# A change to a kernel

A Trainium2 kernel in raw Bass. Each change is traced through the code before it is run; then its result is given, and at the end why.

## The inputs

From the reference program:

~~~python
D_MODEL = 1024
BATCH = 1
SEQ = 256
DEPTH = 2
GRID_W = 64
CTX_LEN = 256
ROPE_THETA = 10000.0
NORM_EPS = 1e-6
NEG_INF = -1e30
BLOCK = 128
WINDOW = 128
A_HEADS = 8
A_KV_HEADS = 2
A_HEAD_DIM = 64
B_HEADS = 4
B_QK_DIM = 64
B_V_DIM = 2 * B_QK_DIM
A_Q_W = A_HEADS * A_HEAD_DIM
A_KV_W = A_KV_HEADS * A_HEAD_DIM
B_QK_W = B_HEADS * 2 * B_QK_DIM
B_V_W = B_HEADS * B_V_DIM
AB_Q_W = A_Q_W + B_QK_W
AB_IN_W = AB_Q_W + 2 * A_KV_W + B_QK_W + B_V_W
AB_OUT_W = A_Q_W + B_V_W
C_HEADS = 16
C_Q_LORA = 384
C_KV_LORA = 256
C_NOPE = 64
C_ROPE = 32
C_V = 64
C_IN_W = C_Q_LORA + C_KV_LORA + C_ROPE
C_OUT_W = C_HEADS * C_V
FFN_HIDDEN = ((8 * D_MODEL + 3 * 256 - 1) // (3 * 256)) * 256
N_EVEN = (DEPTH + 1) // 2
N_ODD = DEPTH // 2
F32 = jnp.float32
DEPTH_2 = 1
HGRN_HEADS = 4
HGRN_DK = 128
HGRN_DV = 128
HGRN_WIDTH = HGRN_HEADS * HGRN_DK
HGRN_CHUNK = 64
SGU_GROUPS = 4
SGU_CHUNK = 128
SGU_WIDTH = 512
SGU_GROUP_DIM = SGU_WIDTH // SGU_GROUPS
N_EXPERTS = 16
EXPERT_FF = 2048
def setup_inputs(seed=0):
    out = dict(first_inputs(seed))
    for name, value in second_inputs(seed + 1).items():
        if name != "x":
            out[name + "_2"] = value
    return out
def setup_inputs(seed=0):
    import zlib
    import numpy as np
    out = dict(_drawn_inputs(seed))
    spreads = {}
    factors = {'ab_sink': 8.0,
     'diff_lambda': 2.82,
     'diff_subln_g': 2.972,
     'mla_q_norm_g': 8.0,
     'mla_kv_norm_g': 3.647,
     'ctx_2': 6.524,
     'c_ctx_2': 8.0,
     'ada_b_2': 2.875,
     'norm_mix_w_2': 3.489,
     'norm_ffn_w_2': 3.742,
     'hgrn_lb_logits_2': 8.0,
     'hgrn_norm_w_2': 8.0,
     'sgu_norm_w_2': 6.056,
     'sgu_b_2': 6.521}
    for name, (base, spread) in spreads.items():
        noise = np.random.default_rng([zlib.crc32(name.encode()), seed]).standard_normal(out[name].shape)
        drawn = base * np.exp(spread * noise) if base else spread * noise
        out[name] = jnp.asarray(drawn.astype(out[name].dtype))
    for name, factor in factors.items():
        out[name] = (out[name] * factor).astype(out[name].dtype)
    return out
~~~

## The kernel

This version passes the check below. Parts that the changes do not touch are left out, as marked.

~~~python
import math
from contextlib import ExitStack
import concourse.bass as bass
import numpy as np
from concourse import mybir
ALU = mybir.AluOpType
ACT = mybir.ActivationFunctionType
F32 = mybir.dt.float32
U8 = mybir.dt.uint8
AX_X = mybir.AxisListType.X
P = 128
D = 1024
KD = D // P
TX = 256
T2 = 2 * TX
# ... lines 16 to 26 left out
LAM_INIT = 0.8 - 0.6 * math.exp(0.0)
# ... lines 28 to 30 left out
NE, EF, CAP = 16, 2048, 32
LEVELS = [64, 32, 16, 8, 4, 2, 1]
SLOTS = 6
SLOT = 4096
# ... lines 35 to 50 stand in the diff
               ("ada_b2", 48), ("norm_g", 64), ("norm_mix", 8), ("norm_ffn", 8),
               ("final", 8), ("subln", 1), ("q_norm", 3), ("kv_norm", 2), ("lb", 16), ("hgrn_norm", 4)):
# ... lines 53 to 55 left out
def tables():
    f = np.zeros((P, TAB_W), np.float32)
    def put(name, a):
        o, w = FT[name]
        f[:a.shape[0], o:o + a.shape[1]] = a
    put("ident", np.eye(P, dtype=np.float32))
    put("ones", np.ones((P, P), np.float32))
    def rope(dim):
        t = np.arange(TX)
        axis = dim // 2
# ... lines 66 to 71 left out
        for half in (0, 2 * q):
# ... lines 73 to 85 left out
    put("perm_c", pc)
    q = np.arange(TX)[:, None]
# ... lines 88 to 96 stand in the diff
    m = []
    for s in LEVELS:
# ... lines 99 to 114 left out
class Signal:
    def __init__(self, sem):
        self.sem, self.planned = sem, 0
    def plan(self, n):
# ... lines 119 to 125 stand in the diff
            return es.enter_context(nc.sbuf_tensor(name, shape, dt))
        def sem(name):
            return es.enter_context(nc.semaphore(name))
        ring = sb("ring", [P, SLOTS, SLOT])
        X = sb("X", [P, KD, T2])
        H = sb("H", [P, KD, T2])
        AR = sb("AR", [P, 15360])
# ... lines 133 to 135 left out
        MOD = sb("MOD", [P, 3, 48, 2])
        AMP = sb("AMP", [P, 3, 2, KD, 2])
        GATE = sb("GATE", [P, 2, 2, KD, 2])
        RS = sb("RS", [P, T2])
# ... lines 140 to 142 left out
        LAM = sb("LAM", [P, 8])
        LB = sb("LB", [P, 6, 8])
        SGS = sb("SGS", [P, 16])
        RTR = sb("RTR", [P, 72])
        ps = es.enter_context(nc.psum_tensor("ps", [P, BANKS, 512], F32))
        def ft(name, n=None, p=P):
            o, w = FT[name]
            return FTAB[0:p, o:o + (n or w)]
        def vec(name, i=0, n=1):
            return VEC[:, VT[name] + i:VT[name] + i + n]
        ident, ones = ft("ident"), ft("ones")
        def ar(off, *dims):
            n = int(np.prod(dims))
            a = AR[:, off:off + n]
            if len(dims) == 1:
                return a
            names = "abc"[:len(dims)]
            return a.rearrange(f"p ({' '.join(names)}) -> p {' '.join(names)}", **dict(zip(names, dims)))
        small_loaded = sem("small_loaded")
        slot_loaded = [sem(f"slot_loaded{i}") for i in range(SLOTS)]
        weights_used = sem("weights_used")
        bank_full = [sem(f"bank_full{i}") for i in range(BANKS)]
        bank_free = [sem(f"bank_free{i}") for i in range(BANKS)]
        out_written = sem("out_written")
# ... lines 167 to 174 left out
        qk_ready = sem("qk_ready")
        svsum_ready = sem("svsum_ready")
# ... lines 177 to 198 stand in the diff
        h_ready = Signal(sem("h_ready"))
        x_ready = Signal(sem("x_ready"))
# ... lines 201 to 206 left out
        jobs, job_at = [], {}
        def job(label, *dmas):
            job_at[label] = len(jobs)
            jobs.append(dmas)
        def rows(w, r0, r1, c0, c1):
            k, n = (r1 - r0) // P, c1 - c0
            return (lambda s: ring[:, s, 0:k * n].rearrange("p (k n) -> p k n", k=k),
                    w[r0:r1, c0:c1].rearrange("(k p) n -> p k n", p=P))
# ... lines 215 to 219 left out
        def ffn_jobs(l):
            w13, w2 = A["ffn_w13"][l], A["ffn_w2"][l]
            for i in range(KF // 2):
                def dst(half):
# ... lines 224 to 246 left out
        for i in range(11):
            c = [512, 1024, 1536, 0, 2048, 2560, 3072, 3584, 4096, 4608, 5120][i]
            job(("in2", i), rows(A["w_in_2"][0], 0, D, c, c + 512))
        job("branch_a", rows(A["w_branch_a_2"][0], 0, 512, 0, D))
# ... lines 251 to 257 stand in the diff
            loads[j % SLOTS] += len(dmas)
            loaded_at.append(16 * loads[j % SLOTS])
        place, takes = {}, [0] * BANKS
        owed = [0]
        def take(pe, key, fixed=False):
            b = BANKS - 1 if fixed else sum(n for n in takes[:TURN]) % TURN
            use = takes[b]
            takes[b] += 1
            place[key] = (b, use + 1)
            if use:
                pe.wait_ge(bank_free[b], use)
            return b
        def mm(out_, lhsT, rhs, start, stop, full=None):
            m = nc.tensor.matmul(out_, lhsT=lhsT, rhs=rhs, start=start, stop=stop)
            if full is not None:
                m.then_inc(bank_full[full], 1)
            elif owed[0]:
                m.then_inc(weights_used, 1)
                owed[0] -= 1
            return m
        def weights(pe, label):
            j = job_at[label]
            pe.wait_ge(slot_loaded[j % SLOTS], loaded_at[j])
            return ring[:, j % SLOTS, :]
        def used():
            owed[0] += 1
            assert owed[0] == 1
        def full_of(eng, key):
            b, use = place[key]
            eng.wait_ge(bank_full[b], use)
            return b
        def freed(eng, key):
            b, use = place[key]
            eng.wait_ge(bank_free[b], use)
        def pe_dense(pe, key, w, col, H_, T, K=KD, M=P, pre=None):
            b = take(pe, key)
            for k in range(K):
                if pre is not None:
                    pe.wait_ge(h_ready.sem, pre.h + (k + 1) * pre.halves)
                mm(ps[0:M, b, 0:T], w[:, k, col:col + M], H_[:, k, 0:T], k == 0, k == K - 1,
                   b if k == K - 1 else None)
        class Chain:
            def __init__(self, eng, own):
                self.eng, self.own, self.n = eng, own, 0
            def step(self, ins):
                self.n += 1
                ins.then_inc(self.own, 1)
                self.eng.wait_ge(self.own, self.n)
            def mark(self, ins, sig, value):
                s = sig.sem if isinstance(sig, Signal) else sig
                ins.then_inc(s, 1)
                self.eng.wait_ge(s, value)
            def free(self, ins, key):
                b, use = place[key]
                ins.then_inc(bank_free[b], 1)
                self.eng.wait_ge(bank_free[b], use)
        V = nc.vector
        S = nc.scalar
# ... lines 316 to 321 left out
        def dve_vectors(c):
# ... lines 323 to 325 left out
                c.free(V.tensor_copy(VEC[:, i * P:(i + 1) * P], ps[:, b, 0:P]), ("vec", i))
# ... lines 327 to 331 left out
            lo = [LB[:, i, :].rearrange("p (d h) -> p d h", d=2) for i in range(6)]
# ... lines 333 to 426 left out
        def act_squares(c, base, chunks, src, sq, wait):
            for k in range(chunks):
                wait(c.eng, k)
                c.mark(S.activation(sq(k), src(k), ACT.Square), squares_ready, base + k + 1)
        def pe_sums(pe, key, chunks, sq, T, wait):
            b = take(pe, key)
            for k in range(chunks):
                wait(pe, k)
                mm(ps[:, b, 0:T], ones, sq(k), k == 0, k == chunks - 1, b if k == chunks - 1 else None)
        def act_rstd(c, key, base, width, T, dst):
            b = full_of(c.eng, key)
            c.free(S.activation(dst, ps[:, b, 0:T], ACT.Ln, scale=1.0 / width, bias=ft("eps")), key)
            c.mark(S.activation(dst, dst, ACT.Exp, scale=-0.5), rstd_ready, base + 1)
# ... lines 440 to 461 left out
            def ready(self, pe):
                pe.wait_ge(h_ready.sem, self.h + KD * self.halves)
# ... lines 464 to 495 left out
        PR = ar(12288, 2, 2, 512)
        PT = ar(14336, 2, 4, P)
# ... lines 498 to 633 left out
        QK = ar(0, 14, T2)
        VA = ar(7168, 4, P)
        VB = ar(7680, 4, 512)
# ... lines 637 to 681 left out
        def dve_rope(c, i, dst, key, tmp, cos, sin, rows=P):
# ... lines 683 to 860 left out
        BC = [ar(7168, HH, T2), ar(9216, HH, T2)]
        E_, QE, KE = ar(11264, HH, TX), ar(12288, HH, TX), ar(13312, HH, TX)
# ... lines 863 to 987 left out
        def act_hgrn_scores(c):
            def raw_copies(n):
                for name, j, _, dst in beside(n):
                    b = full_of(c.eng, (name, j))
                    src = ps[:, b, 0:TX] if name != "sv" else ps[:, b, :].rearrange("p (a t) -> p a t", a=2)
# ... lines 993 to 999 left out
            for d in range(2):
                c.eng.wait_ge(qk_ready, len(LEV) + 1 + d)
                ins = S.activation(E_[:], BC[d][:, :, 0:TX], ACT.Exp)
                c.mark(ins, decay_ready, len(LEV) + 1 + d)
        def dve_hgrn_scores(c):
            def exponents(n):
# ... lines 1006 to 1008 left out
                at = s - 1 if d == 0 else s
# ... lines 1010 to 1038 left out
            for g in range(2):
                b = full_of(c.eng, ("o2", g))
                ins = V.tensor_copy(O2[:, 2 * g:2 * g + 2, :], ps[:, b, :].rearrange("p (a t) -> p a t", a=2))
                c.free(ins, ("o2", g))
        G2, U2 = X[:, 0:4, TX:T2], X[:, 4:8, TX:T2]
        SVW = BC[0][:, :, TX:T2]
# ... lines 1045 to 1058 left out
        def pe_gates(pe):
# ... lines 1060 to 1066 left out
            for g in range(2):
                pe_sums(pe, ("hsum", g), 1, lambda k: HSQ[:, g, :], 512,
                        lambda e, k: e.wait_ge(squares_ready.sem, h_sq + g + 1))
# ... lines 1070 to 1076 stand in the diff
            freed(pe, "wst")
            for t in range(2):
# ... lines 1079 to 1096 left out
        def act_gates(c):
# ... lines 1098 to 1113 left out
            S.activation(SGS[:, 0:8], SGS[:, 0:8], ACT.Exp, scale=-0.5).then_inc(svr_ready, 1)
        def dve_gates(c):
            for g in range(2):
                c.eng.wait_ge(rstd_ready.sem, h_rs + g + 1)
# ... lines 1118 to 1124 left out
            for t in range(2):
                half = SVW[:, 2 * t:2 * t + 2, :]
                if t == 0:
                    c.eng.wait_ge(gates_ready, 2)
                c.step(V.tensor_tensor(YA[:, 2 * t:2 * t + 2, :], half, half, ALU.mult))
# ... lines 1130 to 1136 stand in the diff
            for t in range(2):
                v4 = SVW[:, 2 * t:2 * t + 2, :].rearrange("p a (g c) -> p a g c", g=2)
                r = SGS[:, 4 * t:4 * t + 4].rearrange("p (a g) -> p a g", a=2).unsqueeze(3).broadcast_to([P, 2, 2, P])
                c.step(V.tensor_tensor(v4, v4, r, ALU.mult))
                half = SVW[:, 2 * t:2 * t + 2, :]
# ... lines 1142 to 1152 left out
                c.free(V.tensor_tensor(gate(8 + n), gate(8 + n), ps[:, b, 0:TX], ALU.mult), ("yb", n))
                c.mark(V.tensor_tensor(YA[:, n, :], YA[:, n, :], gate(8 + n), ALU.add), y_ready, n + 1)
            for k in range(KD):
                b = full_of(c.eng, ("y2", k))
                c.free(V.scalar_tensor_tensor(out=X[:, k, 0:TX], in0=ps[:, b, 0:TX], scalar=MOD[:, 2, 16 + k, 0:1],
                                              in1=X[:, k, 0:TX], op0=ALU.mult, op1=ALU.add), ("y2", k))
        HTOK = ar(0, 2, D)
        PICK, PICKG = ar(2048, 2, 512), ar(3072, 2, 512)
# ... lines 1161 to 1375 stand in the diff
        y_at = [ar(0, KD, T2), ar(4096, KD, T2)]
# ... lines 1377 to 1387 left out
        post1f = Post(("ffn", 1), 1, 1, 1, lambda k: yg[:, k, :], lambda k: H[:, k, 0:TX])
# ... lines 1389 to 1395 stand in the diff
        LV = ar(4480, 4, 64)
# ... lines 1397 to 1399 left out
        def _(pe):
# ... lines 1401 to 1412 left out
            pe_out(pe, "y0", "ab_out", lambda k: H[:, k, :], T2, lambda e: e.wait_ge(o_ready.sem, sub_o + 4))
# ... lines 1414 to 1437 left out
            pe_hgrn_scores(pe)
# ... lines 1439 to 1448 stand in the diff
            for j, dmas in enumerate(jobs):
                s = j % SLOTS
                if j >= SLOTS:
# ... lines 1452 to 1464 stand in the diff
                           .broadcast_to([P, 256])).then_inc(side_loaded, 16)
            pool.dma_start(SINK[:], A["ab_sink"][0:1, :].broadcast_to([P, AH])).then_inc(side_loaded, 16)
            pool.dma_start(MASKF, tab_m).then_inc(side_loaded, 16)
# ... lines 1468 to 1471 left out
            pool.dma_start(CTX2, A["ctx_2"][0].rearrange("(t p) n -> p t n", p=P)).then_inc(ctx_loaded, 16)
            for g in range(2):
# ... lines 1474 to 1482 stand in the diff
            act.dma_start(VROW, vrows).then_inc(small_loaded, 16)
            act.dma_start(FTAB[:], tab_f[:, 0:FT_W]).then_inc(small_loaded, 16)
# ... lines 1485 to 1501 left out
            pre2a.act(c, lambda e, k: freed(e, ("ctx2", k)))
            act_hgrn_in(c)
            act_hgrn_scores(c)
# ... lines 1505 to 1513 stand in the diff
            dve.wait_ge(small_loaded, SMALL)
# ... lines 1515 to 1540 left out
            dve_hgrn_scores(c)
# ... lines 1542 to 1556 stand in the diff
    from concourse import mybir as _mybir
# ... lines 1558 to 1560 left out
    tab_f, tab_m = tables()
# ... lines 1562 to 1572 left out
~~~

## The check

Each version is built for the chip and then run in the instruction-level simulator with its race detector on. The run must end, and the outputs must be finite and agree with the reference within bounds. A version can fail by a data race, a semaphore race, a deadlock, NaN or inf, wrong values, a read of memory that it has not written, or a refusal by the build. The simulator fills memory that was never written with NaN and refuses most reads of bytes that still belong to an earlier tile.

## Change 1, to the kernel above

~~~diff
--- before.py
+++ after.py
@@ -35,16 +35,14 @@
 BANKS = 8
 TURN = 7
 SMALL = 16 * 2
-JPE = 12
 FT = {}
 _at = 0
 for _n, _w in (("ident", 128), ("ones", 128), ("perm_ab", 128), ("perm_c", 128), ("cos_ab", 256), ("sin_ab", 256),
-               ("cos_c", 256), ("sin_c", 256), ("window", 512), ("slot", 32), ("eps", 1),
-               ("before", 512)):
+               ("cos_c", 256), ("sin_c", 256), ("window", 512), ("slot", 32), ("eps", 1)):
     FT[_n] = (_at, _w)
     _at += _w
 TAB_W = _at
-FT_W = FT["before"][0]
+FT_W = TAB_W
 VT = {}
 _at = 0
 for _n, _w in (("ada_b0", 48), ("ada_b1", 48), ("c", 8), ("c_ctx", 8), ("c_2", 8), ("c_ctx_2", 8),
@@ -88,9 +86,7 @@
     k = np.arange(TX)[None, :]
     win = np.where(abs(q - k) <= WINDOW, 0.0, NEG).astype(np.float32)
     put("window", np.concatenate([win[:P], win[P:]], 1))
-    bef = (k < q).astype(np.float32)
-    put("before", np.concatenate([bef[:P], bef[P:]], 1))
-    put("slot", np.tile(np.arange(CAP, dtype=np.float32), (P, 1)))
+    put("slot", np.tile(np.arange(1, CAP + 1, dtype=np.float32), (P, 1)))
     put("eps", np.full((P, 1), EPS, np.float32))
     j = np.arange(P)[:, None]
     i = np.arange(P)[None, :]
@@ -119,7 +115,7 @@
         base = self.planned
         self.planned += n
         return base
-def build(nc, A, tab_f, tab_m, vrows, out, last=99):
+def build(nc, A, tab_f, tab_m, vrows, out):
     es = ExitStack()
     with es:
         def sb(name, shape, dt=F32):
@@ -177,22 +173,22 @@
         svr_ready = sem("svr_ready")
         sv_ready = sem("sv_ready")
         y_ready = sem("y_ready")
-        rmax_ready = sem("rmax_ready")
         aff_ready = sem("aff_ready")
         pick_ready = sem("pick_ready")
         ctx_loaded = sem("ctx_loaded")
         late_loaded = sem("late_loaded")
-        xse_ready = sem("xse_ready")
+        exp_ready = sem("exp_ready")
+        sel_ready = sem("sel_ready")
+        amp_ready = sem("amp_ready")
+        fw_loaded = sem("fw_loaded")
+        square_ready = sem("square_ready")
         side_loaded = sem("side_loaded")
         gates_ready = sem("gates_ready")
         x_loaded = sem("x_loaded")
-        silu_done = sem("silu_done")
         hid_done = sem("hid_done")
-        turned = sem("turned")
-        hidt_ready = sem("hidt_ready")
         ye_ready = sem("ye_ready")
+        xt_ready = sem("xt_ready")
         fin_ready = sem("fin_ready")
-        expert_loaded = [sem(f"expert_loaded{i}") for i in range(SLOTS)]
         squares_ready = Signal(sem("squares_ready"))
         rstd_ready = Signal(sem("rstd_ready"))
         scaled_ready = Signal(sem("scaled_ready"))
@@ -251,7 +247,12 @@
         job("branch_b", rows(A["w_branch_b_2"][0], 0, 512, 0, D))
         for i in range(2):
             job(("out2", i), rows(A["w_out_2"][0], 0, D, i * 512, (i + 1) * 512))
-        NJ = len(jobs)
+        for e in range(NE):
+            for i in range(8):
+                w = A[("expert_w_gate_2", "expert_w_up_2")[i // 4]][0, e]
+                job(("gu", e, i), rows(w, (i % 4) * 256, (i % 4 + 1) * 256, 0, EF))
+            for i in range(4):
+                job(("dn", e, i), rows(A["expert_w_down_2"][0, e], i * 512, (i + 1) * 512, 0, D))
         loads = [0] * SLOTS
         loaded_at = []
         for j, dmas in enumerate(jobs):
@@ -1070,7 +1071,7 @@
             for i in range(2, 4):
                 job_chunks(7 + i, "ga", 4 * i)
             b = take(pe, "wst")
-            pe.wait_ge(late_loaded, 80)
+            pe.wait_ge(late_loaded, 64)
             for g in range(4):
                 m = nc.tensor.transpose(ps[:, b, g * P:(g + 1) * P], WS[:, g, :], ident)
             m.then_inc(bank_full[b], 1)
@@ -1130,7 +1131,7 @@
                 ins = V.reduce_sum(SGS[:, 4 * t:4 * t + 4],
                                    YA[:, 2 * t:2 * t + 2, :].rearrange("p a (g c) -> p (a g) c", g=2), axis=AX_X)
                 (c.mark(ins, svsum_ready, 1) if t else c.step(ins))
-            c.eng.wait_ge(late_loaded, 80)
+            c.eng.wait_ge(late_loaded, 64)
             b = full_of(c.eng, "wst")
             c.free(V.tensor_copy(WST[:], ps[:, b, :].rearrange("p (g t) -> p g t", g=4)), "wst")
             c.eng.wait_ge(svr_ready, 1)
@@ -1161,215 +1162,282 @@
         XS = ar(4096, KD, NE * CAP)
         SGT = ar(8192, 4, TX)
         YE = ar(9216, 4, D)
-        SELR = ar(9216, NE, P)
-        AFT = ar(13312, TX)
-        EQ = ar(13824, TX)
-        BEFORE = ar(14336, 2, TX)
+        AFT, LEFT, HIT = ar(9216, TX), ar(9472, TX), ar(9728, TX)
+        OVER, EVEN, TOP = ar(9984, TX), ar(10240, TX), ar(10496, 4, 8)
+        PLACE, CNT = ar(10528, 4, 8), ar(10560, 8)
+        DIAG = ar(10752, KD, P)
+        GT, HS, HT = ar(13312, 512), ar(13824, 512), ar(14336, 4, P)
         RW = ar(14848, KD, NE)
-        GT, HS, HT = ar(13312, 512), ar(13824, 512), ar(14336, 4, P)
-        XSE = ar(14848, 2, KD, CAP)
+        FLAT = H[:].rearrange("p k t -> p (k t)")
+        XT = FLAT[:, 0:2 * D].rearrange("p (t n) -> p t n", t=2)
+        OUT = FLAT[:, 2 * D:4 * D].rearrange("p (t n) -> p t n", t=2)
+        GFR, FWR = X[:, 0:4, TX:T2], X[:, 4:8, TX:T2]
         AFF, RANK, RST = RTR[:, 0:32], RTR[:, 32:64], RTR[:, 64:72]
         aff3, rank3 = (a.rearrange("p (t e) -> p t e", t=2) for a in (AFF, RANK))
+        def pe_xs(pe, g):
+            pe.wait_ge(pick_ready, 1 if g == 0 else 2)
+            for half in range(2):
+                b = take(pe, ("xs", g, half))
+                for k in range(4):
+                    for t in range(2):
+                        mm(ps[:, b, k * P:(k + 1) * P], HTOK[:, t, (4 * half + k) * P:(4 * half + k + 1) * P],
+                           PICK[:, t, g * P:(g + 1) * P], t == 0, t == 1, b if k == 3 and t == 1 else None)
+        def act_xs(c, g):
+            for half in range(2):
+                b = full_of(c.eng, ("xs", g, half))
+                c.free(S.activation(XS[:, 4 * half:4 * half + 4, g * P:(g + 1) * P],
+                                    ps[:, b, :].rearrange("p (k s) -> p k s", k=4), ACT.Copy), ("xs", g, half))
         def pe_route(pe, pre):
-            pre.ready(pe)
+            b = take(pe, "logits")
+            for k in range(KD):
+                pe.wait_ge(h_ready.sem, pre.h + k + 1)
+                mm(ps[0:NE, b, 0:TX], RW[:, k, :], H[:, k, 0:TX], k == 0, k == KD - 1, b if k == KD - 1 else None)
+            def tokens(t, g):
+                b = take(pe, ("htok", t, g))
+                for k in range(4):
+                    m = nc.tensor.transpose(ps[:, b, k * P:(k + 1) * P], H[:, 4 * g + k, t * P:(t + 1) * P], ident)
+                m.then_inc(bank_full[b], 1)
+            tokens(0, 0)
+            b = take(pe, "rt")
+            freed(pe, "logits")
             for t in range(2):
-                b = take(pe, ("rt", t))
-                for k in range(KD):
-                    mm(ps[:, b, 0:NE], H[:, k, t * P:(t + 1) * P], RW[:, k, :], k == 0, k == KD - 1,
-                       b if k == KD - 1 else None)
-            for t in range(2):
-                for g in range(2):
-                    b = take(pe, ("htok", t, g))
-                    for k in range(4):
-                        m = nc.tensor.transpose(ps[:, b, k * P:(k + 1) * P], H[:, 4 * g + k, t * P:(t + 1) * P], ident)
-                    m.then_inc(bank_full[b], 1)
+                m = nc.tensor.transpose(ps[:, b, t * NE:(t + 1) * NE], AFT[0:NE, t * P:(t + 1) * P], ident[0:NE, 0:NE])
+            m.then_inc(bank_full[b], 1)
+            tokens(0, 1)
+            tokens(1, 0)
+            tokens(1, 1)
             pe.wait_ge(aff_ready, 1)
             b = take(pe, "aft")
             for t in range(2):
                 m = nc.tensor.transpose(ps[0:NE, b, t * P:(t + 1) * P], aff3[:, t, :], ident)
             m.then_inc(bank_full[b], 1)
-            freed(pe, "aft")
-            for i in range(NE // 2):
-                b = take(pe, ("abc", i))
-                for a in range(2):
-                    mm(ps[:, b, a * TX:(a + 1) * TX], SELR[0:NE, 2 * i + a, :], AFT[0:NE, :], True, True, b if a else None)
-            pe.wait_ge(pick_ready, 1)
-            for k in range(KD):
-                b = take(pe, ("xs", k))
+            pe.wait_ge(sel_ready, 1)
+            b = take(pe, "rank")
+            for t in range(2):
+                m = nc.tensor.transpose(ps[:, b, t * NE:(t + 1) * NE], HIT[0:NE, t * P:(t + 1) * P], ident[0:NE, 0:NE])
+            m.then_inc(bank_full[b], 1)
+            freed(pe, ("htok", 1, 1))
+            pe_xs(pe, 0)
+        def act_route(c):
+            b = full_of(c.eng, ("htok", 0, 0))
+            c.free(S.activation(HTOK[:, 0, 0:512], ps[:, b, :], ACT.Copy), ("htok", 0, 0))
+            freed(c.eng, "rt")
+            S.activation(AFF, AFF, ACT.Exp).then_inc(exp_ready, 1)
+            for t, g in ((0, 1), (1, 0), (1, 1)):
+                b = full_of(c.eng, ("htok", t, g))
+                c.free(S.activation(HTOK[:, t, g * 512:(g + 1) * 512], ps[:, b, :], ACT.Copy), ("htok", t, g))
+            act_xs(c, 0)
+        def dve_route(c):
+            b = full_of(c.eng, "logits")
+            c.free(V.tensor_copy(AFT[0:NE, :], ps[0:NE, b, 0:TX]), "logits")
+            b = full_of(c.eng, "rt")
+            logits = ps[:, b, 0:2 * NE].rearrange("p (t e) -> p t e", t=2)
+            c.step(V.reduce_max(RST[:, 0:2], logits, axis=AX_X))
+            c.free(V.tensor_tensor(aff3, logits, RST[:, 0:2].unsqueeze(2).broadcast_to([P, 2, NE]), ALU.subtract), "rt")
+            c.eng.wait_ge(exp_ready, 1)
+            c.step(V.reduce_sum(RST[:, 2:4], aff3, axis=AX_X))
+            c.step(V.reciprocal(RST[:, 4:6], RST[:, 2:4]))
+            c.mark(V.tensor_tensor(aff3, aff3, RST[:, 4:6].unsqueeze(2).broadcast_to([P, 2, NE]), ALU.mult),
+                   aff_ready, 1)
+            c.step(V.memset(CNT[0:NE, :], 0.0))
+            one = ft("ones", 1, NE).broadcast_to([NE, TX])
+            aff, left, hit, over, even = (a[0:NE, :] for a in (AFT, LEFT, HIT, OVER, EVEN))
+            b = full_of(c.eng, "aft")
+            c.free(V.tensor_copy(aff, ps[0:NE, b, 0:TX]), "aft")
+            src = aff
+            for i in range(4):
+                c.step(V.max(TOP[0:NE, i, :], src))
+                if i < 3:
+                    low = TOP[0:NE, i, 7:8]
+                    c.step(V.scalar_tensor_tensor(out=hit, in0=aff, scalar=low, in1=one, op0=ALU.is_ge, op1=ALU.mult,
+                                                  accum_out=CNT[0:NE, i + 1:i + 2]))
+                    c.step(V.scalar_tensor_tensor(out=left, in0=src, scalar=low, in1=src, op0=ALU.is_lt, op1=ALU.mult))
+                    src = left
+            at = PLACE[0:NE, :, :]
+            c.step(V.tensor_tensor(at, ft("slot", 8, NE).unsqueeze(1).broadcast_to([NE, 4, 8]),
+                                   CNT[0:NE, 0:4].unsqueeze(2).broadcast_to([NE, 4, 8]), ALU.add))
+            c.step(V.scalar_tensor_tensor(out=at, in0=at, scalar=float(CAP), in1=TOP[0:NE, :, :], op0=ALU.is_gt,
+                                          op1=ALU.max))
+            least = CNT[0:NE, 4:5]
+            c.step(V.tensor_reduce(least, at.rearrange("p a b -> p (a b)"), axis=AX_X, op=ALU.min))
+            c.step(V.scalar_tensor_tensor(out=over, in0=aff, scalar=least, in1=one, op0=ALU.is_gt, op1=ALU.mult,
+                                          accum_out=CNT[0:NE, 5:6]))
+            c.step(V.tensor_scalar(CNT[0:NE, 6:7], CNT[0:NE, 5:6], -1.0, float(CAP), ALU.mult, ALU.add))
+            c.step(V.tensor_scalar(even, aff, least, None, ALU.is_equal))
+            c.step(V.tensor_tensor_scan(left, one, even, 0.0, ALU.mult, ALU.add))
+            c.step(V.scalar_tensor_tensor(out=even, in0=left, scalar=CNT[0:NE, 6:7], in1=even, op0=ALU.is_le,
+                                          op1=ALU.mult))
+            c.step(V.tensor_tensor(over, over, even, ALU.add))
+            c.step(V.tensor_tensor_scan(left, one, over, 0.0, ALU.mult, ALU.add))
+            c.mark(V.tensor_tensor(hit, left, over, ALU.mult), sel_ready, 1)
+            b = full_of(c.eng, "rank")
+            c.free(V.tensor_copy(RANK, ps[:, b, 0:2 * NE]), "rank")
+            n = 0
+            for lo, hi in ((0, 4), (4, NE)):
                 for t in range(2):
-                    mm(ps[:, b, :], HTOK[:, t, k * P:(k + 1) * P], PICK[:, t, :], t == 0, t == 1, b if t else None)
-            for g in range(4):
-                b = take(pe, ("sgt", g))
-                for t in range(2):
-                    m = nc.tensor.transpose(ps[:, b, t * P:(t + 1) * P], PICKG[:, t, g * P:(g + 1) * P], ident)
-                m.then_inc(bank_full[b], 1)
-        def act_route(c):
-            for t in range(2):
-                for g in range(2):
-                    b = full_of(c.eng, ("htok", t, g))
-                    c.free(S.activation(HTOK[:, t, g * 512:(g + 1) * 512], ps[:, b, :], ACT.Copy), ("htok", t, g))
-            c.eng.wait_ge(rmax_ready, 1)
-            for t in range(2):
-                b = place[("rt", t)][0]
-                c.free(S.activation(aff3[:, t, :], ps[:, b, 0:NE], ACT.Exp, bias=RST[:, 2 + t:3 + t],
-                                    accum_out=RST[:, 4 + t:5 + t]), ("rt", t))
-            for k in range(KD):
-                b = full_of(c.eng, ("xs", k))
-                c.free(S.activation(XS[:, k, :], ps[:, b, :], ACT.Copy), ("xs", k))
-            for g in range(4):
-                b = full_of(c.eng, ("sgt", g))
-                c.free(S.activation(SGT[:, g, :], ps[:, b, 0:TX], ACT.Copy), ("sgt", g))
-        def dve_route(c):
-            for t in range(2):
-                b = full_of(c.eng, ("rt", t))
-                c.step(V.reduce_max(RST[:, t:t + 1], ps[:, b, 0:NE], axis=AX_X))
-            c.mark(V.tensor_scalar(RST[:, 2:4], RST[:, 0:2], -1.0, None, ALU.mult), rmax_ready, 1)
-            c.step(V.tensor_copy(SELR[0:NE, :, :], ident[0:NE, 0:NE].unsqueeze(2).broadcast_to([NE, NE, P])))
-            for t in range(2):
-                freed(c.eng, ("rt", t))
-            c.step(V.reciprocal(RST[:, 6:8], RST[:, 4:6]))
-            c.mark(V.tensor_tensor(aff3, aff3, RST[:, 6:8].unsqueeze(2).broadcast_to([P, 2, NE]), ALU.mult),
-                     aff_ready, 1)
-            b = full_of(c.eng, "aft")
-            c.free(V.tensor_copy(AFT[0:NE, :], ps[0:NE, b, 0:TX]), "aft")
-            for i in range(NE // 2):
-                b = full_of(c.eng, ("abc", i))
-                for a in range(2):
-                    for t in range(2):
-                        e = 2 * i + a
-                        mine = aff3[:, t, e:e + 1]
-                        others = ps[:, b, a * TX:(a + 1) * TX]
-                        c.step(V.scalar_tensor_tensor(out=EQ, in0=others, scalar=mine, in1=BEFORE[:, t, :],
-                                                      op0=ALU.is_equal, op1=ALU.mult))
-                        ins = V.scalar_tensor_tensor(out=EQ, in0=others, scalar=mine, in1=EQ, op0=ALU.is_gt, op1=ALU.add,
-                                                     accum_out=rank3[:, t, e:e + 1])
-                        (c.free(ins, ("abc", i)) if a and t else c.step(ins))
-            for t in range(2):
-                p3 = PICK[:, t, :].rearrange("p (e s) -> p e s", e=NE)
-                c.step(V.tensor_tensor(p3, ft("slot").unsqueeze(1).broadcast_to([P, NE, CAP]),
-                                       rank3[:, t, :].unsqueeze(2).broadcast_to([P, NE, CAP]), ALU.is_equal))
+                    p3 = PICK[:, t, :].rearrange("p (e s) -> p e s", e=NE)[:, lo:hi, :]
+                    ins = V.tensor_tensor(p3, ft("slot").unsqueeze(1).broadcast_to([P, hi - lo, CAP]),
+                                          rank3[:, t, lo:hi].unsqueeze(2).broadcast_to([P, hi - lo, CAP]), ALU.is_equal)
+                    (c.mark(ins, pick_ready, n + 1) if t else c.step(ins))
+                n += 1
             for t in range(2):
                 p3 = PICK[:, t, :].rearrange("p (e s) -> p e s", e=NE)
                 g3 = PICKG[:, t, :].rearrange("p (e s) -> p e s", e=NE)
                 ins = V.tensor_tensor(g3, p3, aff3[:, t, :].unsqueeze(2).broadcast_to([P, NE, CAP]), ALU.mult)
-                (c.mark(ins, pick_ready, 1) if t else c.step(ins))
-        w_gate, w_up, w_down = A["expert_w_gate_2"][0], A["expert_w_up_2"][0], A["expert_w_down_2"][0]
-        GB, UB, TB, DB = 0, 2, 4, 6
-        def sp_experts(sp):
-            with sp.Fori(0, NE) as e:
-                for j in range(JPE):
-                    s = (NJ + j) % SLOTS
-                    if j < 8:
-                        w = (w_gate, w_up)[j // 4]
-                        src = w[bass.ds(e, 1), (j % 4) * 256:(j % 4 + 1) * 256, :].rearrange("a (k p) n -> p (a k) n", p=P)
-                        dst = ring[:, s, :].rearrange("p (k n) -> p k n", k=2)
-                    else:
-                        src = w_down[bass.ds(e, 1), (j - 8) * 512:(j - 7) * 512, :].rearrange("a (k p) n -> p (a k) n", p=P)
-                        dst = ring[:, s, :].rearrange("p (k n) -> p k n", k=4)
-                    sp.wait_ge(weights_used, e * JPE + (NJ + j - SLOTS + 1))
-                    sp.dma_start(dst, src).then_inc(expert_loaded[s], 16)
-        def pe_experts(pe):
-            for b in range(BANKS):
-                pe.wait_ge(bank_free[b], takes[b])
-            assert owed[0] == 0
-            with pe.Fori(0, NE // 4) as g:
-                for q in range(4):
-                    par = q % 2
-                    pe.wait_ge(xse_ready, g * 4 + (q + 1))
-                    for half, bank in ((0, GB), (1, UB)):
-                        for i in range(4):
-                            j = 4 * half + i
-                            s = (NJ + j) % SLOTS
-                            pe.wait_ge(expert_loaded[s], (g * 4 + q) * 32 + 16 * (j // SLOTS + 1))
-                            w = ring[:, s, :].rearrange("p (k n) -> p k n", k=2)
-                            for kk in range(2):
-                                k = 2 * i + kk
-                                for t in range(4):
-                                    m = nc.tensor.matmul(ps[32 * t:32 * t + 32, bank + par, :], lhsT=XSE[:, par, k, :],
-                                                         rhs=w[:, kk, t * 512:(t + 1) * 512], start=k == 0, stop=k == 7)
-                            m.then_inc(weights_used, 1)
-                    pe.wait_ge(hid_done, g * 4 + (q + 2))
-                    for i in range(4):
-                        m = nc.tensor.transpose(ps[:, TB + par, i * P:(i + 1) * P], HS[:, i * P:(i + 1) * P], ident)
-                    m.then_inc(turned, 1)
-                    pe.wait_ge(hidt_ready, g * 4 + (q + 1))
-                    for i in range(4):
-                        j = 8 + i
-                        s = (NJ + j) % SLOTS
-                        pe.wait_ge(expert_loaded[s], (g * 4 + q) * 32 + 16 * (j // SLOTS + 1))
-                        w = ring[:, s, :].rearrange("p (k n) -> p k n", k=4)
-                        for cc in range(4):
-                            for t in range(4):
-                                m = nc.tensor.matmul(ps[32 * t:32 * t + 32, DB + par, 0:TX], lhsT=HT[:, cc, 32 * i:32 * i + 32],
-                                                     rhs=w[:, cc, t * TX:(t + 1) * TX], start=i + cc == 0, stop=i + cc == 6)
-                        m.then_inc(weights_used, 1)
-        def act_experts(c):
-            c.step(S.activation(SGS[:, 8:9], ft("eps"), ACT.Silu))
-            with c.eng.Fori(0, NE // 4) as g:
-                for q in range(4):
-                    par = q % 2
-                    c.eng.wait_ge(weights_used, (g * 4 + q) * JPE + (NJ + 4))
-                    c.eng.wait_ge(hid_done, g * 4 + (q + 1))
-                    S.activation(GT, ps[:, GB + par, :], ACT.Silu).then_inc(silu_done, 1)
-                    c.eng.wait_ge(turned, g * 4 + (q + 1))
-                    S.activation(HT.rearrange("p a b -> p (a b)"), ps[:, TB + par, :], ACT.Copy).then_inc(hidt_ready, 1)
-        def dve_experts(c):
-            for k in range(KD):
-                freed(c.eng, ("xs", k))
-            for q in range(2):
-                c.mark(V.tensor_copy(XSE[:, q, :, :], XS[:, :, q * CAP:(q + 1) * CAP]), xse_ready, q + 1)
-            V.memset(SGS[:, 9:10], 0.0).then_inc(hid_done, 1)
-            with c.eng.Fori(0, NE // 4) as g:
-                for q in range(4):
-                    par = q % 2
-                    c.eng.wait_ge(silu_done, g * 4 + (q + 1))
-                    c.eng.wait_ge(weights_used, (g * 4 + q) * JPE + (NJ + 8))
-                    V.tensor_tensor(HS, GT, ps[:, UB + par, :], ALU.mult).then_inc(hid_done, 1)
-                    if q < 2:
-                        src = XS[:, :, bass.ds(g * (4 * CAP) + (q + 2) * CAP, CAP)]
-                    else:
-                        src = XS[:, :, bass.ds((g * (4 * CAP) + (q + 2) * CAP) % (NE * CAP), CAP)]
-                    V.tensor_copy(XSE[:, par, :, :], src).then_inc(xse_ready, 1)
-                    c.eng.wait_ge(weights_used, (g * 4 + q) * JPE + (NJ + 12))
-                    for t in range(4):
-                        dst = YE[32 * q:32 * q + 32, bass.ds(g, 1), t * TX:(t + 1) * TX].rearrange("p a n -> p (a n)")
-                        ins = V.tensor_copy(dst, ps[32 * t:32 * t + 32, DB + par, 0:TX])
-                    ins.then_inc(ye_ready, 1)
-        OUT = ar(0, 2, D)
-        def pe_combine(pe):
-            pe.wait_ge(ye_ready, NE)
-            for k in range(KD):
-                b = take(pe, ("comb", k))
-                for g in range(4):
-                    mm(ps[:, b, 0:TX], YE[:, g, k * P:(k + 1) * P], SGT[:, g, :], g == 0, g == 3, b if g == 3 else None)
-        def dve_combine(c):
-            for k in range(KD):
-                b = full_of(c.eng, ("comb", k))
-                c.free(V.scalar_tensor_tensor(out=X[:, k, 0:TX], in0=ps[:, b, 0:TX], scalar=MOD[:, 2, 40 + k, 0:1],
-                                              in1=X[:, k, 0:TX], op0=ALU.mult, op1=ALU.add), ("comb", k))
-        def pe_final(pe):
-            pe_sums(pe, "sum_final", KD, lambda k: H[:, k, 0:TX], TX,
-                    lambda e, k: e.wait_ge(squares_ready.sem, fin_sq + k + 1))
-            for g in range(2):
-                for t in range(2):
-                    b = take(pe, ("out", t, g))
-                    pe.wait_ge(fin_ready, 4 * g + 4)
+                (c.mark(ins, pick_ready, 3) if t else c.step(ins))
+            for half in range(2):
+                ins = V.tensor_tensor(DIAG[:, 4 * half:4 * half + 4, :], ident.unsqueeze(1).broadcast_to([P, 4, P]),
+                                      MOD[:, 2, 40 + 4 * half:44 + 4 * half, 0:1].broadcast_to([P, 4, P]), ALU.mult)
+                c.mark(ins, amp_ready, half + 1)
+        def pe_first_expert(pe):
+            for g in range(1, 4):
+                pe_xs(pe, g)
+            pe.wait_ge(pick_ready, 3)
+            for h in range(2):
+                b = take(pe, ("sgt", h))
+                for a in range(2):
+                    for t in range(2):
+                        g = 2 * h + a
+                        m = nc.tensor.transpose(ps[:, b, a * TX + t * P:a * TX + (t + 1) * P],
+                                                PICKG[:, t, g * P:(g + 1) * P], ident)
+                m.then_inc(bank_full[b], 1)
+            for t in range(2):
+                for g in range(2):
+                    b = take(pe, ("xt", t, g))
                     for k in range(4):
                         m = nc.tensor.transpose(ps[:, b, k * P:(k + 1) * P], X[:, 4 * g + k, t * P:(t + 1) * P], ident)
                     m.then_inc(bank_full[b], 1)
+            for half in range(2):
+                b = take(pe, ("gf", half))
+                pe.wait_ge(amp_ready, half + 1)
+                mm(ps[:, b, :], ones, DIAG[:, 4 * half:4 * half + 4, :].rearrange("p k n -> p (k n)"), True, True, b)
+        def act_first_expert(c):
+            for g in range(1, 4):
+                act_xs(c, g)
+            for h in range(2):
+                b = full_of(c.eng, ("sgt", h))
+                c.free(S.activation(SGT[:, 2 * h:2 * h + 2, :], ps[:, b, :].rearrange("p (a t) -> p a t", a=2), ACT.Copy),
+                       ("sgt", h))
+            for t in range(2):
+                for g in range(2):
+                    b = full_of(c.eng, ("xt", t, g))
+                    c.free(S.activation(XT[:, t, g * 512:(g + 1) * 512], ps[:, b, :], ACT.Copy), ("xt", t, g))
+        def dve_first_expert(c):
+            for half in range(2):
+                b = full_of(c.eng, ("gf", half))
+                c.free(V.tensor_copy(GFR[:, 2 * half:2 * half + 2, :], ps[:, b, :].rearrange("p (a n) -> p a n", a=2)),
+                       ("gf", half))
+        def pe_combine(pe, g):
+            pe.wait_ge(ye_ready, 4 * g + 4)
+            for t in range(2):
+                for h in range(2):
+                    b = take(pe, ("comb", g, t, h))
+                    mm(ps[:, b, :], SGT[:, g, t * P:(t + 1) * P], YE[:, g, h * 512:(h + 1) * 512], True, True, b)
+        def dve_combine(c, g):
+            for t in range(2):
+                for h in range(2):
+                    b = full_of(c.eng, ("comb", g, t, h))
+                    xt = XT[:, t, h * 512:(h + 1) * 512]
+                    c.free(V.tensor_tensor(xt, xt, ps[:, b, :], ALU.add), ("comb", g, t, h))
+        def pe_experts(pe):
+            for e in range(NE):
+                for half, name in enumerate(("hg", "hu")):
+                    b = take(pe, (name, e))
+                    if half == 0:
+                        for h in range(2):
+                            freed(pe, ("xs", e // 4, h))
+                    for i in range(4):
+                        w = weights(pe, ("gu", e, 4 * half + i)).rearrange("p (k n) -> p k n", k=2)
+                        for kk in range(2):
+                            k = 2 * i + kk
+                            for t in range(4):
+                                mm(ps[32 * t:32 * t + 32, b, :], XS[:, k, e * CAP:(e + 1) * CAP],
+                                   w[:, kk, t * 512:(t + 1) * 512], k == 0, k == 7, b if k == 7 and t == 3 else None)
+                        used()
+                if e == 0:
+                    pe_first_expert(pe)
+                elif e % 4 == 0:
+                    pe_combine(pe, e // 4 - 1)
+                b = take(pe, ("ht", e))
+                pe.wait_ge(hid_done, e + 1)
+                for i in range(4):
+                    m = nc.tensor.transpose(ps[:, b, i * P:(i + 1) * P], HS[:, i * P:(i + 1) * P], ident)
+                m.then_inc(bank_full[b], 1)
+                freed(pe, ("ht", e))
+                b = take(pe, ("ye", e))
+                for i in range(4):
+                    w = weights(pe, ("dn", e, i)).rearrange("p (k n) -> p k n", k=4)
+                    for cc in range(4):
+                        for t in range(4):
+                            mm(ps[32 * t:32 * t + 32, b, 0:TX], HT[:, cc, 32 * i:32 * i + 32],
+                               w[:, cc, t * TX:(t + 1) * TX], i + cc == 0, i + cc == 6,
+                               b if i + cc == 6 and t == 3 else None)
+                    if e + 1 < NE or i < 3:
+                        used()
+            pe_combine(pe, 3)
+        def act_experts(c):
+            for e in range(NE):
+                b = full_of(c.eng, ("hg", e))
+                if e:
+                    full_of(c.eng, ("ht", e - 1))
+                c.free(S.activation(GT, ps[:, b, :], ACT.Silu), ("hg", e))
+                if e == 0:
+                    act_first_expert(c)
+                b = full_of(c.eng, ("ht", e))
+                if e:
+                    full_of(c.eng, ("ye", e - 1))
+                c.free(S.activation(HT.rearrange("p a b -> p (a b)"), ps[:, b, :], ACT.Copy), ("ht", e))
+        def dve_experts(c):
+            for e in range(NE):
+                freed(c.eng, ("hg", e))
+                b = full_of(c.eng, ("hu", e))
+                if e:
+                    full_of(c.eng, ("ht", e - 1))
+                c.free(V.tensor_tensor(HS, GT, ps[:, b, :], ALU.mult), ("hu", e))
+                c.mark(V.memset(CNT[0:1, 7:8], 0.0), hid_done, e + 1)
+                if e == 0:
+                    dve_first_expert(c)
+                    for t in range(2):
+                        for g in range(2):
+                            freed(c.eng, ("xt", t, g))
+                elif e % 4 == 0:
+                    dve_combine(c, e // 4 - 1)
+                b = full_of(c.eng, ("ye", e))
+                g, q = e // 4, e % 4
+                for t in range(4):
+                    ins = V.tensor_tensor(YE[32 * q:32 * q + 32, g, t * TX:(t + 1) * TX], ps[32 * t:32 * t + 32, b, 0:TX],
+                                          GFR[32 * t:32 * t + 32, t, :], ALU.mult)
+                    if t < 3:
+                        c.step(ins)
+                    else:
+                        c.free(ins, ("ye", e))
+                        c.mark(V.memset(CNT[0:1, 7:8], 0.0), ye_ready, e + 1)
         def act_final(c):
-            act_squares(c, fin_sq, KD, lambda k: X[:, k, 0:TX], lambda k: H[:, k, 0:TX],
-                        lambda e, k: freed(e, ("comb", k)))
-            act_rstd(c, "sum_final", fin_rs, D, TX, RS[:, 0:TX])
+            for t in range(2):
+                if t == 0:
+                    c.eng.wait_ge(xt_ready, 1)
+                    c.step(S.activation(OUT[:, 0, :], XT[:, 0, :], ACT.Square, accum_out=RST[:, 0:1]))
+                else:
+                    c.eng.wait_ge(square_ready, 1)
+                c.step(S.activation(RST[:, 2 + t:3 + t], RST[:, t:t + 1], ACT.Ln, scale=1.0 / D, bias=ft("eps")))
+                c.mark(S.activation(RST[:, 4 + t:5 + t], RST[:, 2 + t:3 + t], ACT.Exp, scale=-0.5), rstd_ready, fin_rs + t + 1)
         def dve_final(c):
-            c.eng.wait_ge(rstd_ready.sem, fin_rs + 1)
-            for k in range(KD):
-                c.mark(V.scalar_tensor_tensor(out=X[:, k, 0:TX], in0=X[:, k, 0:TX], scalar=vec("final", k),
-                                                in1=RS[:, 0:TX], op0=ALU.mult, op1=ALU.mult), fin_ready, k + 1)
-            for g in range(2):
-                for t in range(2):
-                    b = full_of(c.eng, ("out", t, g))
-                    c.free(V.tensor_copy(OUT[:, t, g * 512:(g + 1) * 512], ps[:, b, :]), ("out", t, g))
+            for t in range(2):
+                for h in range(2):
+                    b = full_of(c.eng, ("comb", 3, t, h))
+                    xt = XT[:, t, h * 512:(h + 1) * 512]
+                    c.free(V.tensor_tensor(xt, xt, ps[:, b, :], ALU.add), ("comb", 3, t, h))
+                if t == 0:
+                    c.mark(V.memset(CNT[0:1, 7:8], 0.0), xt_ready, 1)
+            c.mark(V.scalar_tensor_tensor(out=OUT[:, 1, :], in0=XT[:, 1, :], scalar=1.0, in1=XT[:, 1, :], op0=ALU.mult,
+                                          op1=ALU.mult, accum_out=RST[:, 1:2]), square_ready, 1)
+            c.eng.wait_ge(fw_loaded, 16)
+            for t in range(2):
+                c.eng.wait_ge(rstd_ready.sem, fin_rs + t + 1)
+                c.mark(V.scalar_tensor_tensor(out=OUT[:, t, :].rearrange("p (a n) -> p a n", a=4),
+                                              in0=XT[:, t, :].rearrange("p (a n) -> p a n", a=4),
+                                              scalar=RST[:, 4 + t:5 + t], in1=FWR, op0=ALU.mult, op1=ALU.mult),
+                       fin_ready, t + 1)
         pre0a = Pre("pre0a", 0, 0, 2)
         sub_sq, sub_rs, sub_o = squares_ready.plan(4), rstd_ready.plan(4), o_ready.plan(4)
         attn0 = Attention(ab_units, pe_ada_beside, dve_ada_beside)
@@ -1389,7 +1457,7 @@
         pre2a = Pre("pre2a", 2, 0, 2)
         h_sq, h_rs, og_o = squares_ready.plan(2), rstd_ready.plan(2), o_ready.plan(4)
         pre2f = Pre("pre2f", 2, 1, 1)
-        fin_sq, fin_rs = squares_ready.plan(KD), rstd_ready.plan(1)
+        fin_rs = rstd_ready.plan(2)
         CTX2 = ar(8192, 2, D)
         XIN = ar(0, 4, D)
         VROW = ar(4096, 3, P)
@@ -1439,10 +1507,7 @@
             pe_gates(pe)
             pre2f.pe(pe)
             pe_route(pe, pre2f)
-            if last > 1:
-                pe_experts(pe)
-                pe_combine(pe)
-                pe_final(pe)
+            pe_experts(pe)
         @block.sync
         def _(sp):
             sp.wait_ge(small_loaded, SMALL)
@@ -1452,13 +1517,10 @@
                     sp.wait_ge(weights_used, j - SLOTS + 1)
                 for dst, src in dmas:
                     sp.dma_start(dst(s), src).then_inc(slot_loaded[s], 16)
-            if last > 1:
-                sp_experts(sp)
-                for t in range(2):
-                    for g in range(2):
-                        freed(sp, ("out", t, g))
-                sp.dma_start(out[0].rearrange("(t p) n -> p t n", p=P), OUT[:]).then_inc(out_written, 16)
-                sp.wait_ge(out_written, 16)
+            for t in range(2):
+                sp.wait_ge(fin_ready, t + 1)
+                sp.dma_start(out[0, t * P:(t + 1) * P, :], OUT[:, t, :]).then_inc(out_written, 16)
+            sp.wait_ge(out_written, 32)
         @block.gpsimd
         def _(pool):
             pool.dma_start(LV.rearrange("p a b -> p (a b)"), A["diff_lambda"].rearrange("l a b -> l (a b)")
@@ -1474,9 +1536,11 @@
                 freed(pool, ("o2", g))
             pool.dma_start(WS, A["sgu_w_2"][0].rearrange("g t s -> t g s")).then_inc(late_loaded, 16)
             pool.dma_start(SGN, A["sgu_norm_w_2"][0:1, :].broadcast_to([P, 512])).then_inc(late_loaded, 16)
-            pool.dma_start(BEFORE, tab_f[:, FT_W:TAB_W].rearrange("p (t k) -> p t k", t=2)).then_inc(late_loaded, 16)
             pool.dma_start(RW, A["router_w_2"][0].rearrange("(k p) e -> p k e", p=P)).then_inc(late_loaded, 16)
             pool.dma_start(SGB[0:1, :], A["sgu_b_2"].rearrange("l g t -> l (g t)")).then_inc(late_loaded, 16)
+            freed(pool, ("yb", KD - 1))
+            pool.dma_start(FWR, A["final_norm_w_2"].rearrange("(o a n) -> o a n", o=1, a=4).broadcast_to([P, 4, TX])
+                           ).then_inc(fw_loaded, 16)
         @block.scalar
         def _(act):
             c = Chain(act, act_step)
@@ -1505,9 +1569,8 @@
             act_gates(c)
             pre2f.act(c, lambda e, k: freed(e, ("y2", k)))
             act_route(c)
-            if last > 1:
-                act_experts(c)
-                act_final(c)
+            act_experts(c)
+            act_final(c)
         @block.vector
         def _(dve):
             c = Chain(dve, dve_step)
@@ -1542,15 +1605,13 @@
             dve_gates(c)
             pre2f.dve(c)
             dve_route(c)
-            if last > 1:
-                dve_experts(c)
-                dve_combine(c)
-                dve_final(c)
+            dve_experts(c)
+            dve_final(c)
 _INS = ['x', 'ctx', 'ada_w', 'ffn_w13', 'ffn_w2', 'ab_w_in', 'ab_w_out', 'ab_sink',
         'diff_lambda', 'mla_w_in', 'mla_wq_b', 'mla_wkv_b',
         'mla_w_out', 'ctx_2', 'ada_w_2', 'w_in_2',
         'sgu_norm_w_2', 'sgu_w_2', 'sgu_b_2', 'w_branch_a_2', 'w_branch_b_2',
-        'w_out_2', 'router_w_2', 'expert_w_gate_2', 'expert_w_up_2', 'expert_w_down_2']
+        'w_out_2', 'router_w_2', 'expert_w_gate_2', 'expert_w_up_2', 'expert_w_down_2', 'final_norm_w_2']
 def kernel(**inputs):
     import numpy as _np
     import concourse.bacc as _bacc
~~~

### Trace

1. Hunks in order.
 - Constants: `JPE` and table `before` go, and `FT_W = TAB_W`. `slot` becomes 1..32.
 - `build` loses `last`. Semaphores are exchanged (`exp_ready`, `sel_ready`, `amp_ready`, `fw_loaded`, `square_ready`, `xt_ready`).
 - Jobs gain 16 x 12 expert loads in the ring.
 - `late_loaded` waits go from 80 to 64, twice.
 - AR views: `AFT`, `LEFT`, `HIT`, `OVER`, `EVEN`, `TOP`, `PLACE`, `CNT`, `DIAG`. H gains `XT` and `OUT`. X's upper half gains `GFR` and `FWR`.
 - Routing, experts, combine and final are rewritten, with banks from `take`.
 - `fin_rs` plans 2. Sync writes two output halves. Pool drops `BEFORE` and adds the `FWR` DMA. Scalar and vector bodies are unrolled. `_INS` gains the norm weight.

2. `late_loaded`: the pool increments are now WS, SGN, RW and SGB, 4 x 16 = 64. Both waits say 64. RW at 14848 is 128 wide and is read by PE only after its own wait for 64. Closed.

3. Ring jobs. `("gu", e, i)` has 256 rows, k=2, n=2048, so 4096 floats, one slot. `("dn", e, i)` has k=4, n=1024, also 4096. Does `owed` reach its assertion?
 - e=0: after `hu` i=3, `used()` sets 1, and the first `mm` of `pe_xs(pe, 1)` has no `full`, so it clears.
 - e=4: `pe_combine` matmuls all carry `full`, so the debt stays until the first `dn` matmul. If dn(4,0) is job J, its load needs `weights_used` >= J-5, and gu(4,7) is J-1, so the held release is not needed. No cycle.
 - e=15: i=3 calls no `used()`. The assertion holds. The Trainium skill's TensorE page says matmuls complete in program order, so a release on the next matmul covers the reads of the former one.

4. Routing. PE waits `pre.h + k + 1` for each chunk, so all eight are in before the H transposes. DVE copies logits to AFT and frees, and PE waits `freed(pe, "logits")` before transposing AFT. ACT's exp waits on `freed "rt"`, and DVE waits `exp_ready` 1. Does the rank match the slots? The scan over 256 tokens gives 1..32 for chosen ones and the product gives 0 elsewhere; `slot` holds 1..32. They match. Thresholds: `CNT[:,1..3]` counts values at or above the 8th, 16th and 24th distinct-block lows, and `CNT[:,0]` is zero from the memset. Each has a writer before its read.

5. `pick_ready`: marks are 1 (experts 0..3, columns 0..127), 2 and 3. `pe_xs` g=0 waits 1, the others wait 2, and PICKG transposes wait 3. Correct.

6. Do the 14 takes in `pe_first_expert` wrap onto held banks with a cycle? `hg(0)` is freed by ACT's Silu before `act_first_expert`; `hu(0)` is freed by DVE before `dve_first_expert`. Each consumer then follows PE's order. No cycle appears.

7. GFR: ones times DIAG gives feature k*128+n on every partition; halves fill GFR 0..1 and 2..3. YE's t-th quarter uses `GFR[32t:32t+32, t, :]`, features t*256 on. One input is in PSUM and one in SBUF, so the two-SBUF-input quadrant rule does not apply. Values are right.

8. FWR overlays U2 and loads after `freed(pool, ("yb", KD - 1))`. Final DVE waits `fw_loaded` 16. The full set of U2 readers is partly in left-out lines; nothing printed contradicts the order. XT covers H chunks 0..3 and is written by ACT after PE's `xt` banks, which follow PE's H reads.

9. AR intervals: `YE = ar(9216, 4, D)` is 9216..13312. AFT 9216, LEFT 9472, HIT 9728, OVER 9984, EVEN 10240, TOP 10496, PLACE 10528, CNT 10560..10568 and DIAG 10752..11776 all lie inside YE. Are they dead by the time YE is written? HIT is read by PE for `rank` long before e=0's YE write. DIAG is read for `gf` before DVE's GFR copy, while YE g=1 is first written at e=4. Those close. CNT does not die: `dve_experts` runs `c.mark(V.memset(CNT[0:1, 7:8], 0.0), hid_done, e + 1)` and the same memset with `ye_ready`, for every e.

10. Where is that element? 10560 + 7 = 10567; minus 9216 is 1351; minus 1024 is 327. It is YE[0, g=1, 327]: expert 4, slot 0, feature 327, in t=1 of that row.
 - e=0..3: the memsets touch g=1 bytes that nobody needs yet.
 - e=4: DVE writes YE[0:32, 1, 256:512] at t=1, steps, and then the `ye_ready` memset puts 0 over it. e=5, 6 and 7 zero it again.
 So expert 4's contribution at that feature for its first-slot token is lost on every schedule.

11. Ordering at e=8. PE runs hg(8), hu(8), then `pe_combine(pe, 1)`, which waits `ye_ready` 8 and reads `YE[:, 1, 0:512]` on all partitions, column 327 included. DVE waits `freed hg(8)` and `full_of hu(8)`, multiplies HS, then memsets CNT[0:1, 7:8] for `hid_done` 9. Does anything order the two? The newest PE work that DVE has waited for is hu(8)'s full, which precedes the combine. PE's wait for `hid_done` 9 comes after the combine. `ye_ready` 8 orders DVE's work up to and including the e=7 memset before the read, not the e=8 memset. The comb banks are waited on by DVE only after the memset. The architecture page of the Trainium skill says engines run in parallel unless semaphores order them, so this write and read of partition 0 are unordered: a data race, independent of the written value being zero.

12. Other combines: g=0 at e=4 reads 9216..10240 and misses the element; g=2 and g=3 also miss it. Thus the unordered pair is exactly the e=8 one. GT, HS and HT reuse closes: ACT waits ht(e-1) full for GT, DVE waits it for HS, and ACT waits ye(e-1) for HT.

13. Final: `xt_ready` 1 follows t=0's adds. ACT's square writes OUT 0 and DVE's writes OUT 1, and `square_ready` covers RST column 1. `rstd_ready` takes fin_rs+1 and +2. Sync waits `fin_ready` 1 and 2, and 32 closes the output.

14. Weighing: two faults share one cause, the dummy memset target inside YE. The race with `pe_combine(pe, 1)` is unordered on every schedule and is met during the run, before outputs are compared. The single zeroed element would show only in the comparison, and perhaps below its bounds. The forecast is a data race.

Verdict before the run: it fails with a data race (chance of passing: 4 in 100).

### Result

The version failed with a data race.

~~~text
RaceCondition: Single-core race (core 0)
WRITE(AR) without proper synchronization with prior op READ(AR) which is PE instruction #4540, but this WRITE is only synchronized with PE instructions through #4537.
Prior Instruction I-5943 :  PE Matmult wait:S[bank_free1]>=97 out=[dt.float32@ps_set+512:[[4096, 128], [1, 512]]] in=[dt.float32@AR_set+10240:[[15360, 128], [1, 512]], dt.float32@AR_set+8576:[[15360, 128], [1, 128]]] start_tensor_calc=True stop_tensor_calc=True tile_size=(128, 128) tile_position=(0, 0)  update:S[bank_full1]++1
Current Instruction I-12865 : DVE Memset wait:S[bank_free5]>=97 out=[dt.float32@AR_set+10567:[[15360, 1], [1, 1]]] mode=Const constant=0  update:S[hid_done]++1
~~~

## Trying a fix

Step 11 found it: the DVE Memset at `AR+10567` updating `hid_done` is `CNT[0:1, 7:8]`; the PE Matmult reading `AR+10240`, 512 wide, with `AR+8576`, is `("comb", 1, 1, 0)`. All three dummy memsets need a target outside `YE`; `SGS` column 9 served before.

~~~diff
--- before.py
+++ after.py
@@ -1395,5 +1395,5 @@
                     full_of(c.eng, ("ht", e - 1))
                 c.free(V.tensor_tensor(HS, GT, ps[:, b, :], ALU.mult), ("hu", e))
-                c.mark(V.memset(CNT[0:1, 7:8], 0.0), hid_done, e + 1)
+                c.mark(V.memset(SGS[0:1, 9:10], 0.0), hid_done, e + 1)
                 if e == 0:
                     dve_first_expert(c)
@@ -1412,5 +1412,5 @@
                     else:
                         c.free(ins, ("ye", e))
-                        c.mark(V.memset(CNT[0:1, 7:8], 0.0), ye_ready, e + 1)
+                        c.mark(V.memset(SGS[0:1, 9:10], 0.0), ye_ready, e + 1)
         def act_final(c):
             for t in range(2):
@@ -1429,5 +1429,5 @@
                     c.free(V.tensor_tensor(xt, xt, ps[:, b, :], ALU.add), ("comb", 3, t, h))
                 if t == 0:
-                    c.mark(V.memset(CNT[0:1, 7:8], 0.0), xt_ready, 1)
+                    c.mark(V.memset(SGS[0:1, 9:10], 0.0), xt_ready, 1)
             c.mark(V.scalar_tensor_tensor(out=OUT[:, 1, :], in0=XT[:, 1, :], scalar=1.0, in1=XT[:, 1, :], op0=ALU.mult,
                                           op1=ALU.mult, accum_out=RST[:, 1:2]), square_ready, 1)
~~~

The markers no longer write any byte of `YE`, so both the race and the zeroed element of expert 4 go. Semaphore counts and space stay as they were. Printed gate code uses only `SGS[:, 0:8]`, and column 9 already took such a memset in the passing version. The remaining risk is a second fault in the output stage, or wrong selection values, which the early stop could have hidden. Chance of passing: 88 in 100.

The patched version passed the check.

The run confirms that the patched version has no race left in the simulator and agrees within bounds; it was not run on a chip. The patch cures the fault: it moves the three stores to another address and keeps the waits and counts, with no overlap given up. "All three dummy memsets need a target outside `YE`" is too strong: the `xt_ready` memset follows `full_of` of `("comb", 3, 0, 1)`, after the g = 1 reads. No run tested that hunk alone.

## Why change 1 failed

The deciding rule comes from the code and the message: a store that exists only to carry a semaphore is still a store to its address. It needs the same order against readers as any other write, and no semaphore gave it that order against the g = 1 combine.

Before the change, the one such memset wrote `SGS[:, 9:10]`, outside AR, so no view of AR could meet it.

A chip would be harmed (not run): `ye_ready` memsets at e = 4 to 7 zero expert 4's first-slot feature 327 before the combine, in order. The raced store itself likely only puts 0 over 0.

The trace in hindsight. The forecast was right. Steps 9 to 11 decided it, and they hold. Recounted: 10567 - 9216 - 1024 = 327; the 14 takes are 6 + 2 + 4 + 2; the job bound J-5 holds. Step 8 rested on left-out lines for the U2 readers; the patched version keeps the `FWR` load and the check raised no objection. The zeroed element of step 10 is gone from the patched version too, since its memsets write outside AR; no run shows whether the bounds would have caught it.

To carry over. When an engine marks progress with a dummy store into scratch, compute that word's address and compare it with every view of the same buffer still live at each trip, the last reader's included.
